# A change to a kernel

A Trainium2 kernel in Tile. Each change is traced through the code before it is run; then its result is given, and at the end why.

## The inputs

From the reference program:

~~~python
D_MODEL = 1024
BATCH = 1
SEQ = 2048
DEPTH = 1
DEC_BATCH = 1
DEC_SEQ = 2048
PAST_LEN = 128
HEAD_DIM = 64
N_HEADS = 8
N_KV_HEADS = 2
Q_PER_KV = N_HEADS // N_KV_HEADS
ATTN_WIDTH = N_HEADS * HEAD_DIM
KV_WIDTH = N_KV_HEADS * HEAD_DIM
N_FGROUPS = 8
FGROUP_DIM = 64
F_WIDTH = N_FGROUPS * FGROUP_DIM
MIX_WIDTH = ATTN_WIDTH + F_WIDTH
IN_WIDTH = ATTN_WIDTH + 2 * KV_WIDTH + ATTN_WIDTH + F_WIDTH + F_WIDTH
PLE_DIM = 256
GRID_W = 64
Q_BLOCK = 128
ROPE_THETA = 10000.0
EPS = 1e-6
kernel_name = "hybrid_gqa_fnet_encoder"
_drawn_inputs = setup_inputs
def setup_inputs(seed: int = 0) -> dict:
    key = jax.random.key(seed)
    ks = jax.random.split(key, 16)
    f32 = jnp.float32
    nrm = lambda k, shape, s: jax.random.normal(k, shape, f32) * s
    return {
        "x_prompt": nrm(ks[0], (BATCH, SEQ, D_MODEL), 1.0),
        "x_sample": nrm(ks[1], (DEC_BATCH, DEC_SEQ, D_MODEL), 1.0),
        "p_prompt": nrm(ks[2], (DEPTH, BATCH, SEQ, PLE_DIM), 1.0),
        "p_sample": nrm(ks[3], (DEPTH, DEC_BATCH, DEC_SEQ, PLE_DIM), 1.0),
        "g_norm": 1.0 + nrm(ks[4], (DEPTH, D_MODEL), 0.02),
        "w_in": nrm(ks[5], (DEPTH, D_MODEL, IN_WIDTH), D_MODEL ** -0.5),
        "g_q": 1.0 + nrm(ks[6], (DEPTH, HEAD_DIM), 0.02),
        "g_k": 1.0 + nrm(ks[7], (DEPTH, HEAD_DIM), 0.02),
        "w_fmix": nrm(ks[8], (DEPTH, N_FGROUPS, FGROUP_DIM, FGROUP_DIM), FGROUP_DIM ** -0.5),
        "w_out": nrm(ks[9], (DEPTH, MIX_WIDTH, D_MODEL), MIX_WIDTH ** -0.5),
        "g_ple": 1.0 + nrm(ks[10], (DEPTH, D_MODEL), 0.02),
        "w_ple_gate": nrm(ks[11], (DEPTH, D_MODEL, D_MODEL), D_MODEL ** -0.5),
        "w_ple": nrm(ks[12], (DEPTH, PLE_DIM, D_MODEL), PLE_DIM ** -0.5),
        "g_final": 1.0 + nrm(ks[13], (D_MODEL,), 0.02),
    }
def setup_inputs(seed=0):
    import zlib
    import numpy as np
    out = dict(_drawn_inputs(seed))
    spreads = {}
    factors = {'g_norm': 7.738,
     'g_q': 8.0,
     'g_k': 8.0,
     'g_ple': 64.0,
     'g_final': 7.503,
     'p_prompt': 2.987,
     'p_sample': 2.979,
     'w_ple_gate': 4.461,
     'w_ple': 2.982}
    for name, (base, spread) in spreads.items():
        noise = np.random.default_rng([zlib.crc32(name.encode()), seed]).standard_normal(out[name].shape)
        drawn = base * np.exp(spread * noise) if base else spread * noise
        out[name] = __import__('jax').numpy.asarray(drawn.astype(out[name].dtype))
    for name, factor in factors.items():
        out[name] = (out[name] * factor).astype(out[name].dtype)
    return out
~~~

## The kernel

This version passes the check below. Parts that the changes do not touch are left out, as marked.

~~~python
import math
from contextlib import ExitStack
import numpy as np
import concourse.bass as bass
import concourse.tile as tile
import concourse.bass_isa as bass_isa
from concourse import mybir
F32 = mybir.dt.float32
F16 = mybir.dt.float16
I32 = mybir.dt.int32
AF = mybir.ActivationFunctionType
ALU = mybir.AluOpType
AX = mybir.AxisListType
PSUM = bass.MemoryType.PSUM
SEQ = 2048
DM = 1024
NT = 16
# ... lines 18 to 20 left out
W_EXP = 14
QK_EXP = 9
V_SC = 2.0 ** -18
K_ONE = 2.0 ** 12
CAP = 5.0
# ... lines 26 to 32 stand in the diff
FP = 2
RATE = 1.15
FIRST, SLOW = 30, 0.85
# ... lines 36 to 40 left out
_E = mybir.EngineType
ALL = {_E.PE, _E.Activation, _E.DVE, _E.Pool, _E.SP}
# ... lines 43 to 56 left out
def shape_constants():
    f = np.float32
    order = token_order()
    inv = (f(10000.0) ** (-np.arange(16, dtype=f) / f(16))).astype(f)
# ... lines 61 to 81 left out
        mm = 128 - m if conj else m
        i, slot = (0, 1) if mm == 64 else (groups[g].index(mm), 0)
# ... lines 84 to 105 left out
    sc = 1.0 / math.sqrt(2048 * 64)
    m12 = np.stack([np.cos(a), np.sin(a)], 1) * sc
    m12 = np.concatenate([m12, m12], -1)
    ident = np.eye(128)
    return dict(
        c_rope=np.ascontiguousarray(rope),
# ... lines 112 to 114 left out
        c_m12=np.ascontiguousarray(m12.astype(f)),
        c_ident=ident.astype(f),
    )
class Build:
    def __init__(self, ctx, tc, a, y):
# ... lines 120 to 122 left out
        ep = ctx.enter_context
        self.const = ep(tc.tile_pool(name="const", bufs=1))
        self.st = ep(tc.tile_pool(name="st", bufs=2))
        self.psF = ep(tc.tile_pool(name="psF", bufs=3, space=PSUM))
# ... lines 127 to 133 stand in the diff
        self.kTd = [d(f"kTd{s}", (2, 128, NT, 2, 128), F16) for s in range(2)]
        self.vd = [d(f"vd{s}", (2, 128, NT, 64), F32) for s in range(2)]
        self.gd = [d(f"gd{s}", (128, NT, 512), F32) for s in range(2)]
# ... lines 137 to 143 stand in the diff
        self.nx += 1
        if self.psX is not None and self.nx % 8 < 5:
            return self.psX.tile([128, 512], F32, name="ps_x")
        return self.psF.tile([128, 512], F32, name="ps_f")
    def defer(self, fn, first=False):
        if self.dq is None:
# ... lines 150 to 155 left out
        (self.d1 if first else self.dq).append(go)
# ... lines 157 to 168 left out
        for _ in range(min(n, len(self.slow))):
# ... lines 170 to 180 left out
    def after(self, ticket, more=0):
        while self.dq is not None and (ticket[0] is None or self.nflush <= ticket[0] + more):
            yield None
    def keep(self, name, shape, dt=F32):
        return self.const.tile(shape, dt, name=name, tag=name)
    def rsqrt(self, x, n, u="", e=None, st=None):
        st = st or self.st
        e = e or self.nc.vector
        tl = lambda m: st.tile([128, n], F32, name=f"rs{u}{n}_{m}", tag=f"rs{u}{n}_{m}", bufs=2)
# ... lines 190 to 208 left out
    def pow2(self, name, m, exp):
        nc, st = self.nc, self.st
        mm = st.tile([128, 1], F32, name="p2_mm")
        nc.gpsimd.partition_all_reduce(mm[:], m, 128, bass_isa.ReduceOp.max)
        return self.pow2_all(name, mm, exp)
    def pow2_all(self, name, mm, exp):
# ... lines 215 to 219 left out
        s = self.keep(name + "_s", [128, 1])
        i = self.keep(name + "_i", [128, 1])
# ... lines 222 to 225 left out
    def scaled(self, name, ap, f):
        t = self.keep(name, [128, 1])
        self.nc.vector.tensor_scalar(out=t[:], in0=ap, scalar1=f, scalar2=None, op0=ALU.mult)
        return t
    def mul1(self, name, a, b):
# ... lines 231 to 252 stand in the diff
                m2 = st.tile([128, 8], F32, name="w_m2")
                nc.vector.tensor_tensor(out=m2[:], in0=mx[:], in1=g[:], op=ALU.mult)
                mx = m2
            m1 = st.tile([128, 1], F32, name="w_m1")
            nc.vector.tensor_reduce(out=m1[:], in_=mx[:], op=ALU.max, axis=AX.X, apply_absolute_value=True)
            mm = st.tile([128, 1], F32, name="p2_mm")
            nc.gpsimd.partition_all_reduce(mm[:], m1[:], 128, bass_isa.ReduceOp.max)
            yield 0.0
            s, i = self.pow2_all("w_" + name, mm, W_EXP)
            self.sc[name] = i
            if g is not None:
                gs = st.tile([128, 8], F32, name="w_gs")
                nc.vector.tensor_scalar(out=gs[:], in0=g[:], scalar1=s[:], scalar2=None, op0=ALU.mult)
# ... lines 266 to 279 stand in the diff
        def load(j):
            if j < 2 * nk:
                sl[j] = pool.tile([128, 512], F32, name="w_st", tag="w2k", bufs=self.nw2k)
                nc.sync.dma_start(sl[j][:, :cols], src[j % nk * 128:(j % nk + 1) * 128, :])
        for j in range(ahead):
            load(j)
            yield
        mx = st.tile([128, 8], F32, name="w_mx")
        for k in range(nk):
            load(k + ahead)
            self.defer(lambda w=sl.pop(k), k=k: nc.vector.tensor_reduce(
                out=mx[:, k:k + 1], in_=w[:, :cols], op=ALU.max, axis=AX.X, apply_absolute_value=True))
            yield
        f = [None] * nk
        def scale():
# ... lines 295 to 322 left out
        src = [self.a[n].rearrange("a o (t r) d -> r (a o t) d", t=NT) for n in ("p_prompt", "p_sample")]
        self.ptd = nc.dram_tensor("ptd", (2 * NT, 128, 4, 128), F16, kind="Internal").ap()
        self.pb = self.keep("pb", [128, 2 * NT])
        tl = {}
        def load(i):
            if i < NT:
                tl[i] = pool.tile([128, 2, 256], F32, name="p_in", tag="w2k", bufs=self.nw2k)
                j = 2 * i % NT
                nc.sync.dma_start(tl[i][:], src[2 * i // NT][:, j:j + 2, :])
# ... lines 332 to 357 left out
    def mm(self, ps, lhs, rhs, n=512, ks=8):
        i = 0
        for k in range(ks):
            for ia, ib in SPLIT3:
                self.nc.tensor.matmul(ps, lhs(ia, k), rhs(ib, k), start=(i == 0), stop=(i == 3 * ks - 1))
                i += 1
            if k + 1 < ks:
                yield 3 * n / 2400
        yield 3 * n / 2400
    def load_dft1x(self, pool, dma):
        self.dft1x = pool.tile([128, 2, 128], F32, name="dft1x", bufs=1)
        for i in range(2):
            dma(self.dft1x[:, i], self.a["c_dft1"][i])
    def setup(self, tmp):
        nc, a = self.nc, self.a
        self.gn = self.keep("gn", [128, 8])
        self.gp = self.keep("gp", [128, 8])
        nc.gpsimd.dma_start(self.gn[:], a["g_norm"].rearrange("o (k p) -> p (o k)", p=128))
        nc.gpsimd.dma_start(self.gp[:], a["g_ple"].rearrange("o (k p) -> p (o k)", p=128))
        self.gb = {}
# ... lines 378 to 389 stand in the diff
        nc.gpsimd.dma_start(self.ident[:], a["c_ident"])
    def setup2(self, tmp):
        nc, a, st = self.nc, self.a, self.st
        self.gqk = []
        for n in ("g_q", "g_k"):
            gb = self.gb[n]
            m = st.tile([128, 1], F32, name="g_m")
            nc.vector.tensor_reduce(out=m[:], in_=gb[:], op=ALU.max, axis=AX.X, apply_absolute_value=True)
            s, i = self.pow2_all(n, m, QK_EXP)
            self.sc[n] = i
            ns = self.scaled(n + "_n", s[:], -1.0)
            t = tmp.tile([128, 128], F32, name=n + "_t")
            nc.vector.tensor_scalar(out=t[:, :64], in0=gb[:], scalar1=s[:], scalar2=None, op0=ALU.mult)
            for d in range(4):
                src = d ^ 1
# ... lines 405 to 421 stand in the diff
            self.inv(n)
        for n in ("q", "kv"):
            t = self.mul1("sq_" + n, self.sc["inv_" + n][:], self.sc["inv_" + n][:])
            self.sc["ms_" + n] = self.scaled("ms_" + n, t[:], 1.0 / HD)
        t = self.mul1("qk_i", self.sc["g_q"][:], self.sc["g_k"][:])
        self.sc["s_scale"] = self.scaled("s_scale", t[:], HD ** -0.5)
# ... lines 428 to 438 stand in the diff
    def scales3(self):
        for n in ("pg0", "pg1"):
            self.sc["h_" + n] = self.scaled("h_" + n, self.sc[n][:], 0.5 / U_SC)
        for n in ("wp0", "wp1"):
            h = self.scaled("h_" + n, self.sc[n][:], 0.5 * 2.0 ** -W_EXP)
            self.sc["p_" + n] = self.keep("p_" + n, [128, 2 * NT])
            self.nc.vector.tensor_scalar(out=self.sc["p_" + n][:], in0=self.pb[:], scalar1=h[:], scalar2=None,
                                         op0=ALU.mult)
# ... lines 447 to 467 stand in the diff
                nc.sync.dma_start(x[:], self.xrow(s, c * CH + tt))
                X.setdefault(i, []).append(x)
        def sq_u(i):
            SU[i] = st.tile([128, CH], F32, name="n_su", bufs=3)
            for tt in range(CH):
                j = P.tile([128, 2 * DM], F16, name="jk", tag="sq", bufs=1)
                nc.scalar.activation(j[:, :DM], X[i][tt][:], AF.Square, accum_out=SU[i][:, tt:tt + 1])
        def square_z(i):
            sq = P.tile([128, CH, 10, 64], F32, name="sq", tag="sq", bufs=1)
            nc.scalar.activation(sq[:], Z[i][0][:], AF.Square)
            return sq
        def newton(iq, iu, sq):
            ms = P.tile([128, 11 * CH], F32, name="n_ms", bufs=2)
            q, u = ms[:, :10 * CH].rearrange("p (t h) -> p t h", t=CH), ms[:, 10 * CH:]
            if sq is not None:
                ss = P.tile([128, CH, 10], F32, name="q_ss", bufs=2)
                nc.vector.tensor_reduce(out=ss[:], in_=sq[:], op=ALU.add, axis=AX.X)
                for m, sl, _, _ in heads:
                    nc.vector.tensor_scalar(out=q[:, :, sl], in0=ss[:, :, sl], scalar1=self.sc["ms_" + m][:],
                                            scalar2=EPS, op0=ALU.mult, op1=ALU.add)
            else:
                nc.vector.memset(ms[:, :10 * CH], 1.0)
            if iu is not None:
                nc.vector.tensor_scalar(out=u, in0=SU.pop(iu)[:], scalar1=1.0 / DM / U_SC ** 2,
                                        scalar2=EPS / U_SC ** 2, op0=ALU.mult, op1=ALU.add)
            else:
                nc.vector.memset(u, 1.0)
            r = self.rsqrt(ms[:], 11 * CH, "q", st=P)
            if iu is not None:
                R[iu] = r[:, 10 * CH:]
            if sq is not None:
                rq = r[:, :10 * CH].rearrange("p (t h) -> p t h", t=CH)
                rs = P.tile([128, CH, 10], F32, name="q_rs", bufs=2)
                for m, sl, _, _ in heads:
                    nc.vector.tensor_scalar(out=rs[:, :, sl], in0=rq[:, :, sl], scalar1=self.sc["inv_" + m][:],
                                            scalar2=None, op0=ALU.mult)
                return rs
        def hi_u(i):
            HL[i] = []
            for tt in range(CH):
                hl = PU.tile([128, 2, DM], F16, name="hl", bufs=2)
                nc.scalar.activation(hl[:, 0, :], X[i][tt][:], AF.Copy, scale=R[i][:, tt:tt + 1])
                HL[i].append(hl)
        def lo_u(i, tt):
            s, c = steps[i]
            if tt == 0:
                U[i] = P.tile([128, CH, 2, 8, 128], F16, name="uc", bufs=3)
            uc = U[i]
            hl = HL[i][tt]
            nc.vector.scalar_tensor_tensor(out=hl[:, 1, :], in0=X[i][tt][:], scalar=R[i][:, tt:tt + 1],
                                           in1=hl[:, 0, :], op0=ALU.mult, op1=ALU.subtract)
            self.transpose_hl(hl, uc[:, tt])
            if tt == 1:
                del X[i], HL[i], R[i]
        def mm_q(i, tt):
# ... lines 523 to 528 stand in the diff
            if tt == 0:
# ... lines 530 to 540 stand in the diff
            def late():
                nc.vector.tensor_reduce(out=self.vmax[s][:, t:t + 1], in_=pkv[:, 128:256], op=ALU.max, axis=AX.X,
                                        apply_absolute_value=True)
                stores_next.append(lambda: nc.sync.dma_start(
# ... lines 545 to 550 stand in the diff
            T1[i] = t1 = P.tile([128, CH, 10, 64], F32, name="t1", bufs=2)
            rt = RT[i]
            for _, sl, nh, g in heads:
                nc.gpsimd.tensor_tensor(out=t1[:, :, sl, :], in0=qn[:, :, sl, :],
                                        in1=rt[:, g, :, 0:64].unsqueeze(2).to_broadcast([128, CH, nh, 64]),
                                        op=ALU.mult)
            del Z[i]
        def rope_q(i):
            qn, t1, rt = QN.pop(i), T1[i], RT.pop(i)
            t2 = P.tile([128, CH, 10, 64], F32, name="t2", bufs=1)
            r5 = lambda ap: ap.rearrange("p h (a b c) -> p h a b c", a=2, b=2)
            for _, sl, nh, g in heads:
# ... lines 563 to 570 left out
        def hi_q(i):
            t1 = T1[i]
# ... lines 573 to 580 left out
        def lo_q(i):
            s, c = steps[i]
            t1 = T1.pop(i)
            qs, ks = QS.pop(i)
            nc.vector.tensor_tensor(out=qs[:, :, :, 1, :], in0=t1[:, :, 0:8, :], in1=qs[:, :, :, 0, :], op=ALU.subtract)
            for tt in range(CH):
# ... lines 587 to 597 left out
                stores_next.append(st_)
        def sweep_part(us):
            while us > 0 and sweeps:
                try:
                    us -= next(sweeps[0])
                    if done:
                        done.append(True)
                        if len(done) % NBF == 0:
# ... lines 606 to 617 stand in the diff
            if ok(i - 1):
                load_rope(i - 1)
            stores, stores_next = stores_next, []
            for f in stores:
                f()
            del stores[:]
            if ok(i + 3):
                sq_u(i + 3)
            sq = square_z(i - 1) if ok(i - 1) else None
            if ok(i - 1):
                VL.pop((i - 1, 1))()
# ... lines 629 to 632 left out
            rs = None
            if ok(i - 1) or ok(i + 2):
                rs = newton(i - 1 if ok(i - 1) else None, i + 2 if ok(i + 2) else None, sq)
# ... lines 636 to 642 stand in the diff
                hi_u(i + 2)
                for tt in range(CH):
                    lo_u(i + 2, tt)
            if ok(i + 4):
                load_x(i + 4, 1)
            if ok(i - 2):
# ... lines 649 to 658 stand in the diff
                self.drain(bg)
                for f in stores_next:
                    f()
# ... lines 662 to 697 stand in the diff
    def sweep_f(self, s, c, uc, pool, W):
# ... lines 699 to 723 stand in the diff
        w2k = lambda n, k=512: pool.tile([128, 512], F32, name=n, tag="w2k", bufs=self.nw2k)
        n = CH * 128
        for r in range(4):
            ps = self.bank()
            yield from self.mm(ps[:, :n], lambda b, k: W["ga"][:, b, k, r * 128:(r + 1) * 128],
                               lambda b, k: uc[:, :, b, k, :], n)
            gt = w2k("gat")
            def more(r=r, gt=gt):
                nc.vector.tensor_reduce(out=self.tmax[s][:, c * 4 + r:c * 4 + r + 1], in_=gt[:, :n], op=ALU.max,
                                        axis=AX.X, apply_absolute_value=True)
                nc.gpsimd.dma_start(self.agd[s][1, r * 128:(r + 1) * 128, c * n:(c + 1) * n], gt[:, :n])
            self.silu2(gt[:, :n], ps[:, :n], self.sc["h_ga"], w2k("th"), more)
# ... lines 736 to 742 left out
    def fourier2(self, s, pool, hook=lambda: None):
        nc = self.nc
        w2k = lambda n: pool.tile([128, 512], F32, name=n, tag="w2k", bufs=self.nw2k)
# ... lines 746 to 772 left out
        def mix(t, fT, fx):
# ... lines 774 to 786 left out
            def both():
                for y in range(2):
                    nc.vector.tensor_tensor(out=fo[y][:], in0=ps[:], in1=fo[1][:],
                                            op=ALU.subtract if y else ALU.add)
                    nc.gpsimd.tensor_tensor(out=fo[y][:], in0=fo[y][:], in1=GF.pop((t, y))[:], op=ALU.mult)
            def fin():
                for y in range(2):
                    nc.vector.tensor_reduce(out=self.fmax[s][:, 2 * t + y:2 * t + y + 1], in_=fo[y][:], op=ALU.max,
                                            axis=AX.X, apply_absolute_value=True)
# ... lines 796 to 801 left out
        nc.sync.dma_start(cx[:], self.a["c_dft2x"])
        for t in range(FP):
# ... lines 804 to 810 stand in the diff
            g, c = [G.pop((t, i)) for i in range(2)], C.pop(t)
            fT = pool.tile([128, 4, 2, 128], F32, name="fT", bufs=2)
            fx = None
            for i in range(2):
                ps = self.bank()
# ... lines 816 to 818 left out
                nc.scalar.activation(fT[:, :, :, 64 * i:64 * i + 64], ps[:].rearrange("p (r y d) -> p r y d", r=4, y=2),
                                     AF.Copy, scale=self.sc["h_gf"][:])
# ... lines 821 to 823 left out
                u = next(prev, None)
                if u is not None:
                    yield u
            if t == 0:
                fx = pool.tile([128, 4, 128], F32, name="fx", bufs=1)
                ps = self.bank()
# ... lines 830 to 832 left out
                nc.scalar.activation(fx[:], ps[:].rearrange("p (r d) -> p r d", r=4), AF.Copy,
                                     scale=self.sc["h_gf"][:])
                yield 0.86
# ... lines 836 to 850 stand in the diff
            a, b = [[(s, kv, t) for t in range(NT)] for kv in range(2)]
            head, tail = (a[:LAG], []) if s else ([], b[NT - LAG:])
            a, b = a[len(head):], b[:NT - len(tail)]
            mix = sorted([((i + 0.5) / len(a), 0, x) for i, x in enumerate(a)] +
                         [((i + 0.5) / len(b) + 1e-3, 1, x) for i, x in enumerate(b)])
            units += head + [x for _, _, x in mix] + tail
        return units
    def attention(self, kvp):
# ... lines 859 to 862 left out
        kt, vt, Q, P, O, MX, ACC, AT, M4 = {}, {}, {}, {}, {}, {}, {}, {}, {}
# ... lines 864 to 872 left out
        def load_q(u):
            s, kv, t = units[u]
            q1, q2 = [(pool if u > 1 else kvp).tile([128, 4, 128], F16, name=f"q{b}" if u > 1 else f"q{b}_0",
                                                    bufs=3 if u > 1 else 2) for b in (1, 2)]
            src = self.qTd[s][t][:, 4 * kv:4 * kv + 4, :]
# ... lines 878 to 880 left out
        def scores(u, j):
            s, kv, t = units[u]
            q1, q2 = Q[u]
            P[u, j] = p = pool.tile([128, 2, 512], F32, name="p32", bufs=P32)
# ... lines 885 to 944 left out
            at = pool.tile([128, 2, 128], F32, name="at", bufs=2)
# ... lines 946 to 1013 left out
        mm = st.tile([128, 4], F32, name="mx4r")
# ... lines 1015 to 1022 left out
        sc, inv = self.pow2_all(f"mix{s}", b, W_EXP)
# ... lines 1024 to 1026 left out
        sc = []
        yield from self.after(self.defer(lambda: sc.append(self.mix_max(s))), 1)
        yield from self.after(self.defer(lambda: out.append(self.mix_scale(s, sc[0]))))
    def outp(self, pool0, ow, open_pool):
# ... lines 1031 to 1033 left out
        X, M, PT, HT, IN, TK, TM = ({} for _ in range(7))
        ok = lambda t: 0 <= t < N2
        def load(t):
            ag = pool0.tile([128, 3, 4, 128], F32, name="ag", bufs=1)
            IN[t] = ag
            d = self.agd[t // NT].rearrange("a (k p) c -> a p k c", p=128)[:, :, :, t % NT * 128:(t % NT + 1) * 128]
            return [
                lambda: nc.sync.dma_start(ag[:, 0], d[0]),
                lambda: nc.sync.dma_start(ag[:, 2], d[1]),
                lambda: nc.sync.dma_start(ag[:, 1].rearrange("p k q -> p (k q)"), self.fod[t // NT][t % NT]),
                *[lambda: None] * PAD,
                lambda: TM.update({t: self.defer(lambda: nc.gpsimd.tensor_tensor(
                    out=ag[:, 0], in0=ag[:, 0], in1=ag[:, 2], op=ALU.mult))}),
            ]
        def load_x(t):
            X[t] = pool.tile([128, DM], F32, name="h", bufs=4)
            nc.sync.dma_start(X[t][:], self.xrow(t // NT, t % NT))
# ... lines 1051 to 1095 left out
                sq = pool.tile([128, DM], F16, name="sq", bufs=1)[:]
# ... lines 1097 to 1143 left out
        first = load(0)
# ... lines 1145 to 1155 left out
        for t in range(N2 + 2):
# ... lines 1157 to 1172 left out
            if ok(t - 1):
                yield from along(out3(t - 1, 0), pr)
            if ok(t):
                yield from self.after(TK[t])
# ... lines 1177 to 1181 left out
                    t4 = out4(t - 2, r)
                yield us
            if ok(t - 1):
# ... lines 1185 to 1190 stand in the diff
                yield from self.after(t3)
                load_x(t + 1)
                yield from pr
                yield from self.after(tm.pop())
    def drain(self, g):
        for _ in g:
            pass
    def interleave(self, att, fill, total, steps):
        budget, done, n, live = 0.0, 0.0, float(steps), True
        self.dq = []
        for share in att:
            if n > 0:
                budget += max(total - done - budget, 0.0) / n * share
# ... lines 1204 to 1219 left out
    def run(self):
        nc, tc, a = self.nc, self.tc, self.a
        w_in = a["w_in"][0]
        cols = dict(q=(0, 512), kv=(512, 768), ga=(768, 1280), f=(1280, 1792), gf=(1792, 2304))
        pool = lambda n, b=1, **k: tc.tile_pool(name=n, bufs=b, reuse_waits="tile", **k)
        w_stack = ExitStack()
        with pool("psA", 5, space=PSUM) as self.psX, pool("A", side="right") as A:
            with pool("A1", side="right") as A1:
                u_stack = ExitStack()
                AU = u_stack.enter_context(pool("AU", side="right"))
                def early():
                    u_stack.close()
# ... lines 1232 to 1268 stand in the diff
                        yield from self.weight_far(f"wo{n}", a["w_out"][0][:, c], 512, None, A1)
# ... lines 1270 to 1284 stand in the diff
        self.psO = att_stack.enter_context(pool("psO", 1, space=PSUM))
        fill_stack = ExitStack()
        def att():
            yield self.atts.send(AP)
            yield from self.atts
        def fill():
            self.nw2k = NW
            C0 = fill_stack.enter_context(pool("C0", side="right"))
            with pool("B", side="right") as B:
                self.bd = B.tile([128, 2, 4, 128], F32, name="bd")
                nc.sync.dma_start(self.bd[:], self.bdd)
# ... lines 1296 to 1298 left out
                        w = pool.tile([128, 2, 8, 512], F16, name="w_" + n, tag="w16")
# ... lines 1300 to 1302 left out
                wl = [lambda n=n, k=k, p=p: wload(n, k, p)
                      for n, p in (("wo0", WP), ("wo1", WP), ("pg0", WP1), ("pg1", WP)) for k in range(4)]
                self.WF.clear()
                def hook(n=1):
                    for _ in range(n):
                        if wl:
                            wl.pop(0)()
                yield from self.fourier2(0, B, hook)
                out, go = self.outp(C0, ow, lambda: fill_stack.enter_context(pool("C", side="right"))), None
                for us in self.fourier2(1, B, hook):
                    go = go or next(out)
                    yield us
                hook(16)
            while not go:
# ... lines 1317 to 1323 stand in the diff
        att_stack.close()
        with pool("psD", 5, space=PSUM) as self.psX:
            self.drain(f)
        fill_stack.close()
        w_stack.close()
    def out_consts(self, pool):
# ... lines 1330 to 1332 left out
        return (wp, gfin), [lambda n=n: nc.sync.dma_start(wp[n][:], self.wd[f"wp{n}"]) for n in range(2)] + [
            lambda: nc.sync.dma_start(gfin[:], a["g_final"].rearrange("(o d) -> o d", o=1).to_broadcast([128, DM]))]
_INS = ["x_prompt", "x_sample", "p_prompt", "p_sample", "g_norm", "w_in", "g_q", "g_k", "w_fmix", "w_out",
# ... lines 1336 to 1340 left out
def arrange(inputs):
    order = token_order().reshape(-1)
    src = {n: np.ascontiguousarray(inputs[n]) for n in _INS}
    for n in ("x_prompt", "x_sample", "p_prompt", "p_sample"):
        src[n] = np.ascontiguousarray(src[n][..., order, :])
# ... lines 1346 to 1351 left out
def kernel(**inputs):
# ... lines 1353 to 1356 left out
    src = arrange(inputs)
# ... lines 1358 to 1365 left out
~~~

## The check

Each version is built for the chip and then run in the instruction-level simulator with its race detector on. The run must end, and the outputs must be finite and agree with the reference within bounds. A version can fail by a data race, a semaphore race, a deadlock, NaN or inf, wrong values, a read of memory that it has not written, or a refusal by the build. The simulator fills memory that was never written with NaN and refuses most reads of bytes that still belong to an earlier tile. Tile gives a tile its slot at its first write; tiles of one tag take their slots in the order in which the code first writes them, while other ready work may be reordered; a deadlock over slots is found when the kernel is built. The race detector takes semaphore waits and drains, with what follows from them, as order. Queue order serves between TensorE's matmuls and transposes, except in the row-tile case below; on another engine it does not order a compute instruction's write after an earlier compute instruction's read, whatever the distance. It also counts as data races, when nothing orders them, two engines on one PSUM bank and 32-partition quadrant, reads included; two matmuls from different row tiles of one tiling mode into one bank and quadrant; and two Pool instructions in which different Q7 cores both read or both write the same 16 partitions, the cores being counted from each operand's start partition. A wait on an engine's compute instruction covers its earlier compute instructions. Most reads of SBUF or PSUM bytes last written under another tensor's name are refused, padding included.

## Change 1, to the kernel above

~~~diff
--- before.py
+++ after.py
@@ -26,7 +26,6 @@
 FILL = 755.0
 AHEAD = 13
 PVG = 4
-NBG = 20
 NBF = 5
 NW = 14
 AH = 2
@@ -127,7 +126,7 @@
         self.psX, self.nx = None, 0
         self.dq, self.d1, self.nflush, self.bg = None, [], 0, iter(())
         self.slow, self.passed, self.step = [], set(), 0
-        self.nw2k = 9
+        self.nw2k = 10
         self.sc = {}
         d = lambda n, s, t: nc.dram_tensor(n, s, t, kind="Internal").ap()
         self.qTd = [d(f"qTd{s}", (NT, 128, 8, 128), F16) for s in range(2)]
@@ -137,7 +136,6 @@
         self.gfd = [d(f"gfd{s}", (NT, 128, 512), F32) for s in range(2)]
         self.fod = [d(f"fod{s}", (NT, 128, 512), F32) for s in range(2)]
         self.agd = [d(f"agd{s}", (2, 512, SEQ), F32) for s in range(2)]
-        self.roped = d("roped", (128, 2, NT, 128), F32)
         self.bdd = d("bdd", (128, 2, 4, 128), F32)
         self.wd = {}
     def bank(self):
@@ -231,22 +229,21 @@
         t = self.keep(name, [128, 1])
         self.nc.vector.tensor_tensor(out=t[:], in0=a, in1=b, op=ALU.mult)
         return t
-    def weights(self, blocks, pool, tag, bufs):
+    def weights(self, blocks, stage, ahead):
         nc, st = self.nc, self.st
         sl = {}
-        def load(b, k):
-            if b < len(blocks):
-                _, src, cols, _, _ = blocks[b]
-                w = pool.tile([128, 512], F32, name="w_st", tag=tag, bufs=bufs)
-                nc.sync.dma_start(w[:, :cols], src[k * 128:(k + 1) * 128, :])
-                sl[b, k] = w
-        for k in range(8):
-            load(0, k)
-        yield 0.0
+        def load(i):
+            if i < 8 * len(blocks):
+                _, src, cols, _, _ = blocks[i // 8]
+                sl[i] = stage(i % 8, cols)
+                nc.sync.dma_start(sl[i], src[i % 8 * 128:(i % 8 + 1) * 128, :])
+        for i in range(ahead):
+            load(i)
+            yield "loaded" if i == 7 else 0.0
         for b, (name, src, cols, g, dest) in enumerate(blocks):
             mx = st.tile([128, 8], F32, name="w_mx")
             for k in range(8):
-                nc.vector.tensor_reduce(out=mx[:, k:k + 1], in_=sl[b, k][:, :cols], op=ALU.max, axis=AX.X,
+                nc.vector.tensor_reduce(out=mx[:, k:k + 1], in_=sl[8 * b + k], op=ALU.max, axis=AX.X,
                                         apply_absolute_value=True)
                 yield 0.0
             if g is not None:
@@ -266,14 +263,14 @@
             dest = dest()
             yield 0.0
             for k in range(8):
-                w = sl.pop((b, k))
+                w = sl.pop(8 * b + k)
                 f = gs[:, k:k + 1] if g is not None else s[:]
-                nc.scalar.activation(dest[:, 0, k, :], w[:, :cols], AF.Copy, scale=f)
-                nc.vector.scalar_tensor_tensor(out=dest[:, 1, k, :], in0=w[:, :cols], scalar=f, in1=dest[:, 0, k, :],
+                nc.scalar.activation(dest[:, 0, k, :], w, AF.Copy, scale=f)
+                nc.vector.scalar_tensor_tensor(out=dest[:, 1, k, :], in0=w, scalar=f, in1=dest[:, 0, k, :],
                                                op0=ALU.mult, op1=ALU.subtract)
                 del w
-                load(b + 1, k)
-                yield 0.0
+                load(8 * b + k + ahead)
+                yield "split" if k == 7 else 0.0
     def weight_far(self, name, src, cols, g, pool):
         nc, st = self.nc, self.st
         sl, ahead, nk = {}, AH, src.shape[0] // 128
@@ -378,12 +375,6 @@
         for n in ("g_q", "g_k"):
             self.gb[n] = tmp.tile([128, 64], F32, name="b_" + n)
             nc.gpsimd.dma_start(self.gb[n][:], a[n].to_broadcast([128, 64]))
-        self.m12 = tmp.tile([64, 2, 128], F32, name="m12")
-        nc.gpsimd.dma_start(self.m12[:], a["c_m12"])
-        self.wfm = tmp.tile([64, 8, 64], F32, name="wfm")
-        nc.gpsimd.dma_start(self.wfm[:], a["w_fmix"].rearrange("o g c d -> c (o g) d"))
-        self.bd0 = tmp.tile([128, 2, 4, 128], F32, name="bd0")
-        nc.gpsimd.memset(self.bd0[:], 0.0)
         self.dft1 = self.keep("dft1", [128, 128])
         nc.gpsimd.dma_start(self.dft1[:], a["c_dft1"][2])
         self.ident = self.keep("ident", [128, 128])
@@ -405,17 +396,27 @@
                 nc.vector.tensor_scalar(out=t[:, 64 + 16 * d:80 + 16 * d], in0=gb[:, 16 * src:16 * src + 16],
                                         scalar1=(ns if d % 2 == 0 else s)[:], scalar2=None, op0=ALU.mult)
             self.gqk.append(t)
-        m12, wf, bd = self.m12, self.wfm, self.bd0
+        self.tmax = [self.keep(f"tmax{s}", [128, 32]) for s in range(2)]
+        self.vmax = [self.keep(f"vmax{s}", [128, 16]) for s in range(2)]
+        self.fmax = [self.keep(f"fmax{s}", [128, 16]) for s in range(2)]
+    def channel_map(self, pool):
+        nc, a = self.nc, self.a
+        tl = lambda n, *s: pool.tile(list(s), F32, name=n, tag="w2k", bufs=self.nw2k)
+        m12, wf, bd = tl("m12", 64, 2, 128), tl("wfm", 64, 8, 64), [tl("bd", 128, 4, 128) for _ in range(2)]
+        nc.sync.dma_start(m12[:], a["c_m12"])
+        nc.sync.dma_start(wf[:], a["w_fmix"].rearrange("o g c d -> c (o g) d"))
+        for v in range(2):
+            nc.gpsimd.memset(bd[v][:], 0.0)
+        for _ in range(4):
+            yield
         for v in range(2):
             ps = self.bank()
             nc.tensor.matmul(ps[:], m12[:, v, :], wf[:].rearrange("c g d -> c (g d)"), start=True, stop=True)
             pv = ps[:].rearrange("p (r e d) -> p r e d", e=2, d=64)
-            nc.vector.tensor_copy(bd[0:64, v, :, 0:64], pv[0:64, :, 0, :])
-            nc.vector.tensor_copy(bd[64:128, v, :, 64:128], pv[64:128, :, 1, :])
-        nc.sync.dma_start(self.bdd, bd[:])
-        self.tmax = [self.keep(f"tmax{s}", [128, 32]) for s in range(2)]
-        self.vmax = [self.keep(f"vmax{s}", [128, 16]) for s in range(2)]
-        self.fmax = [self.keep(f"fmax{s}", [128, 16]) for s in range(2)]
+            nc.vector.tensor_copy(bd[v][0:64, :, 0:64], pv[0:64, :, 0, :])
+            nc.vector.tensor_copy(bd[v][64:128, :, 64:128], pv[64:128, :, 1, :])
+            yield
+            nc.sync.dma_start(self.bdd[:, v], bd[v][:])
     def scales(self):
         st = self.st
         for n in ("q", "kv"):
@@ -428,11 +429,14 @@
         self.sc["s_nscale"] = self.scaled("s_nscale", t[:], -(HD ** -0.5))
     def inv(self, n):
         self.sc["inv_" + n] = self.scaled("inv_" + n, self.sc[n][:], 1.0 / U_SC)
-    def scales2(self):
-        for n in ("ga", "f", "gf"):
-            self.inv(n)
-        for n in ("ga", "gf"):
-            self.sc["h_" + n] = self.scaled("h_" + n, self.sc["inv_" + n][:], 0.5)
+    def scale_f(self):
+        self.inv("f")
+    def scale_gf(self):
+        self.inv("gf")
+        self.sc["h_gf"] = self.scaled("h_gf", self.sc["inv_gf"][:], 0.5)
+    def scale_ga(self):
+        self.inv("ga")
+        self.sc["h_ga"] = self.scaled("h_ga", self.sc["inv_ga"][:], 0.5)
         t = self.mul1("va_i", self.sc["inv_kv"][:], self.sc["h_ga"][:])
         self.sc["a_bound"] = t
         self.sc["a_scale"] = self.scaled("a_scale", t[:], 1.0 / V_SC)
@@ -447,21 +451,25 @@
     def xrow(self, s, t):
         v = self.a["x_prompt" if s == 0 else "x_sample"]
         return v.rearrange("o (t r) d -> t (o r) d", t=NT)[t]
-    def project(self, P, PU, W, early):
+    def project(self, P, PU, W, early, wkv, wq, bg, mid):
         nc, st = self.nc, self.st
         CH, NC = 2, NT // 2
         order = [0] * NC + [1] * NC
         steps = [(s, order[:i].count(s)) for i, s in enumerate(order)]
         n = len(steps)
         v3 = lambda ap: ap.rearrange("p (h d) -> p h d", d=64)
-        X, SU, R, HL, U, Z, QN, T1, QS, VL, RT, PQ = ({} for _ in range(12))
+        X, SU, R, HL, U, Z, QN, T1, QS, VL, RT, PQ, PK = ({} for _ in range(13))
         stores, stores_next = [], []
         ok = lambda j: j is not None and 0 <= j < n
         heads = (("q", slice(0, 8), 8, 0), ("kv", slice(8, 10), 2, 1))
         def load_rope(i):
             c = steps[i][1]
             RT[i] = P.tile([128, 2, CH, 128], F32, name="rt", bufs=2)
-            nc.sync.dma_start(RT[i][:], self.roped[:, :, c * CH:(c + 1) * CH, :])
+            nc.sync.dma_start(RT[i][:, 1], self.a["c_rope"][c * CH:(c + 1) * CH].rearrange("t p d -> p t d"))
+        def rope_tables(i):
+            for g in range(2):
+                nc.gpsimd.tensor_tensor(out=RT[i][:, g], in0=RT[i][:, 1], op=ALU.mult,
+                                        in1=self.gqk[g][:].unsqueeze(1).to_broadcast([128, CH, 128]))
         def load_x(i, tt):
                 s, c = steps[i]
                 x = PU.tile([128, DM], F32, name="x", bufs=5)
@@ -523,6 +531,11 @@
             PQ[i, tt] = self.bank()
             uc = U[i]
             self.drain(self.mm(PQ[i, tt][:], lambda b, k: uc[:, tt, b, k, :], lambda b, k: W["q"][:, b, k, :]))
+        def mm_kv(i, tt):
+            PK[i, tt] = self.bank()
+            uc = U[i]
+            self.drain(self.mm(PK[i, tt][:, :256], lambda b, k: uc[:, tt, b, k, :], lambda b, k: W["kv"][:, b, k, :],
+                               256))
         def mm_tile(i, tt):
             s, c = steps[i]
             t = c * CH + tt
@@ -530,11 +543,10 @@
                 Z[i] = (P.tile([128, CH, 10, 64], F32, name="z", bufs=2),
                         P.tile([128, CH, 2, 64], F32, name="vs", bufs=2))
             z, vs = Z[i]
-            uc = U[i]
             if (i, tt) not in PQ:
                 mm_q(i, tt)
-            pq, pkv = PQ.pop((i, tt)), self.bank()
-            self.drain(self.mm(pkv[:, :256], lambda b, k: uc[:, tt, b, k, :], lambda b, k: W["kv"][:, b, k, :], 256))
+                mm_kv(i, tt)
+            pq, pkv = PQ.pop((i, tt)), PK.pop((i, tt))
             nc.scalar.activation(z[:, tt, 0:8, :], v3(pq[:]), AF.Copy)
             nc.scalar.activation(z[:, tt, 8:10, :], v3(pkv[:, 0:128]), AF.Copy)
             nc.scalar.activation(vs[:, tt], v3(pkv[:, 128:256]), AF.Copy, scale=V_SC)
@@ -545,6 +557,7 @@
                     self.vd[s][:, :, t, :].rearrange("v p d -> p v d"), vs[:, tt]))
             VL[i, tt] = late
         def norm_q(i, rs):
+            rope_tables(i)
             QN[i] = qn = P.tile([128, CH, 10, 64], F32, name="qn", bufs=1)
             nc.gpsimd.tensor_tensor(out=qn[:], in0=Z[i][0][:], in1=rs[:].unsqueeze(3).to_broadcast([128, CH, 10, 64]),
                                     op=ALU.mult)
@@ -606,12 +619,21 @@
                             next(bg, None)
                 except StopIteration:
                     del sweeps[0]
-        def weights_part():
-            for _ in range(NBG):
-                if not done:
-                    done.extend([True] * (next(bg) is True))
         sweeps, done = [], []
-        def iteration(i, bg):
+        def append(i):
+            sweeps.append(self.sweep_chunk(*steps[i], U.pop(i), P, self.WF))
+        def make_u(i, iq=None):
+            sq = square_z(iq) if iq is not None else None
+            rs = newton(iq, i, sq)
+            hi_u(i)
+            for tt in range(CH):
+                lo_u(i, tt)
+            if iq is not None:
+                norm_q(iq, rs)
+        def until(g, word):
+            while next(g) != word:
+                pass
+        def iteration(i):
             nonlocal stores, stores_next
             if ok(i + 4):
                 load_x(i + 4, 0)
@@ -636,7 +658,6 @@
             if ok(i):
                 mm_tile(i, 0)
             sweep_part(1000.0 if i < n else (10.0, 8.0, 7.0, 100.0)[i - n])
-            weights_part()
             if ok(i - 1):
                 norm_q(i - 1, rs)
             if ok(i + 2):
@@ -649,10 +670,9 @@
                 hi_q(i - 2)
             if ok(i):
                 VL.pop((i, 0))()
-            weights_part()
             if ok(i):
                 mm_tile(i, 1)
-                sweeps.append(self.sweep_chunk(*steps[i], U.pop(i), P, self.WF))
+                append(i)
             if i == n - 3:
                 early()
             if i == n + 3:
@@ -662,36 +682,65 @@
                 del stores_next[:]
         for tt in range(CH):
             load_x(0, tt)
-        yield
+        until(wkv, "loaded")
+        for _ in range(2):
+            next(wq)
         sq_u(0)
+        newton(None, 0, None)
+        hi_u(0)
+        for _ in range(3):
+            next(wkv)
+        for tt in range(CH):
+            lo_u(0, tt)
+        until(wq, "loaded")
+        until(wkv, "split")
+        until(bg, "loaded")
         for tt in range(CH):
             load_x(1, tt)
-        yield
-        newton(None, 0, None)
-        hi_u(0)
         for tt in range(CH):
-            yield
-            lo_u(0, tt)
+            mm_kv(0, tt)
+        until(wq, "split")
+        for tt in range(CH):
+            mm_q(0, tt)
+        mid()
+        for tt in range(CH):
+            mm_tile(0, tt)
+        VL.pop((0, 0))()
+        append(0)
+        until(bg, "split")
+        sweep_part(10.0)
+        sq_u(1)
+        make_u(1)
         load_x(2, 0)
         load_x(2, 1)
         load_x(3, 0)
-        yield
+        load_rope(0)
+        until(bg, "split")
+        for f in stores_next:
+            f()
+        del stores_next[:]
         for tt in range(CH):
-            mm_q(0, tt)
-        sq_u(1)
-        newton(None, 1, None)
-        hi_u(1)
-        lo_u(1, 0)
-        yield
+            mm_tile(1, tt)
+        VL.pop((0, 1))()
+        sweep_part(11.9)
+        VL.pop((1, 0))()
+        sq_u(2)
         load_x(3, 1)
-        lo_u(1, 1)
-        sq_u(2)
-        yield
-        bg = yield
-        for i in range(n + 4):
-            while i == 1 and not done:
-                done.extend([True] * (next(bg) is True))
-            iteration(i, bg)
+        until(bg, "split")
+        next(bg)
+        done.append(True)
+        sweep_part(1000.0)
+        append(1)
+        make_u(2, 0)
+        load_x(4, 0)
+        load_x(4, 1)
+        sq_u(3)
+        make_u(3)
+        load_x(5, 0)
+        load_x(5, 1)
+        sq_u(4)
+        for i in range(2, n + 4):
+            iteration(i)
     def sweep_chunk(self, s, c, uc, pool, W):
         yield from self.sweep_f(s, c, uc, pool, W)
         yield from self.sweep_ga(s, c, uc, pool, W)
@@ -699,25 +748,28 @@
         nc = self.nc
         CH = 2
         w2k = lambda n, k=512: pool.tile([128, 512], F32, name=n, tag="w2k", bufs=self.nw2k)
+        F = {}
+        def first(tt):
+            t = c * CH + tt
+            pf = self.bank()
+            nc.tensor.matmul(pf[:], self.dft1[:] if t % 8 else self.dft1x[:, t // 8], F.pop(tt)[:], start=True, stop=True)
+            ge = w2k("ge")
+            nc.scalar.activation(ge[:], pf[:], AF.Copy)
+            nc.gpsimd.dma_start(self.gd[s][:, t, :], ge[:])
+            return 0.86
+        for tt in range(CH):
+            ps = self.bank()
+            yield from self.mm(ps[:], lambda b, k: uc[:, tt, b, k, :], lambda b, k: W["f"][:, b, k, :])
+            F[tt] = w2k("ft")
+            nc.scalar.activation(F[tt][:], ps[:], AF.Copy, scale=self.sc["inv_f"][:])
         for tt in range(CH):
             t = c * CH + tt
-            lhs = lambda b, k: uc[:, tt, b, k, :]
-            dft1 = self.dft1[:] if t % 8 else self.dft1x[:, t // 8]
             ps = self.bank()
-            yield from self.mm(ps[:], lhs, lambda b, k: W["f"][:, b, k, :])
-            ft = w2k("ft")
-            nc.scalar.activation(ft[:], ps[:], AF.Copy, scale=self.sc["inv_f"][:])
-            ps = self.bank()
-            yield from self.mm(ps[:], lhs, lambda b, k: W["gf"][:, b, k, :])
+            yield from self.mm(ps[:], lambda b, k: uc[:, tt, b, k, :], lambda b, k: W["gf"][:, b, k, :])
             gt = w2k("gt")
             self.silu2(gt[:], ps[:], self.sc["h_gf"], w2k("th"),
                        lambda t=t, gt=gt: nc.gpsimd.dma_start(self.gfd[s][t], gt[:]))
-            pf = self.bank()
-            nc.tensor.matmul(pf[:], dft1, ft[:], start=True, stop=True)
-            yield 0.86
-            ge = w2k("ge")
-            nc.scalar.activation(ge[:], pf[:], AF.Copy)
-            nc.gpsimd.dma_start(self.gd[s][:, t, :], ge[:])
+            yield first(tt)
     def sweep_ga(self, s, c, uc, pool, W):
         nc = self.nc
         CH = 2
@@ -804,7 +856,8 @@
             loads(t)
         while todo:
             todo.pop(0)()
-            yield 0.0
+        for _ in range(3):
+            yield None
         prev = iter(())
         for t in range(8):
             loads(t + FP)
@@ -836,15 +889,6 @@
             prev = mix(t, fT, fx)
         yield from prev
         yield from self.after(self.tick, 1)
-    def rope_tables(self, pool):
-        nc = self.nc
-        tab = pool.tile([128, NT, 128], F32, name="rope1")
-        nc.gpsimd.dma_start(tab[:], self.a["c_rope"].rearrange("t p d -> p t d"))
-        for i in range(2):
-            g = tab if i else pool.tile([128, NT, 128], F32, name="rope0")
-            nc.gpsimd.tensor_tensor(out=g[:], in0=tab[:], in1=self.gqk[i][:].unsqueeze(1).to_broadcast([128, NT, 128]),
-                                    op=ALU.mult)
-            nc.gpsimd.dma_start(self.roped[:, i], g[:])
     def unit_order(self):
         units = []
         for s in range(2):
@@ -1185,6 +1229,9 @@
                 PT.pop(t - 1)
                 HT.pop(t - 1)
                 tf = TK[t - 1]
+            if t == 0:
+                for _ in range(4):
+                    yield None
             if ok(t):
                 tk = out2(t, q)
             if ok(t + 1):
@@ -1232,37 +1279,44 @@
                     KV = w_stack.enter_context(pool("kv"))
                     self.atts = self.attention(KV)
                     next(self.atts)
-                    self.WP1 = w_stack.enter_context(pool("wts1"))
                 W, self.WF = {}, {}
                 block = lambda n, d: (n, w_in[:, cols[n][0]:cols[n][1]], cols[n][1] - cols[n][0], self.gn, d)
                 for n in ("q", "kv"):
                     W[n] = A.tile([128, 2, 8, cols[n][1] - cols[n][0]], F16, name="wr_" + n)
                 manual = tc.manual_schedule(engines=ALL)
                 manual.__enter__()
-                with pool("A0") as A0:
-                    self.setup(A0)
-                    self.load_dft1x(A1, nc.gpsimd.dma_start)
-                    pj = self.project(A1, AU, W, early)
-                    wq = self.weights([block(n, lambda n=n: W[n]) for n in ("q", "kv")], A0, "w_st", 14)
-                    for p, w in ((1, 1), (1, 2), (1, 3), (1, 4), (1, 9), (1, 9), (1, 9)):
-                        for _ in range(p):
-                            next(pj)
-                        for _ in range(w):
-                            next(wq)
-                    self.drain(wq)
-                    self.setup2(A0)
-                    self.rope_tables(A0)
-                    self.scales()
-                next(pj)
+                self.setup(A1)
+                self.load_dft1x(A1, nc.gpsimd.dma_start)
                 WP = w_stack.enter_context(pool("wts", 3))
+                held = {}
+                def places(tags, m):
+                    def stage(k, cols):
+                        if k % m == 0:
+                            tag, n = tags[k // m]
+                            held[tag, k // m] = A1.tile([128, m, cols], F32, name="w_" + tag, tag=tag, bufs=n)
+                        t = held[tags[k // m][0], k // m]
+                        if k % m == m - 1:
+                            del held[tags[k // m][0], k // m]
+                        return t[:, k % m, :]
+                    return stage
+                def stage(k, cols):
+                    return A1.tile([128, 512], F32, name="w_st", tag="w2k", bufs=self.nw2k)[:, :cols]
                 def wtile(n):
                     def go():
                         self.WF[n] = WP.tile([128, 2, 8, 512], F16, name="w_" + n, tag="w16")
                         return self.WF[n]
                     return go
+                wkv = self.weights([block("kv", lambda: W["kv"])], places([("qn", 1), ("t2", 1)], 4), 8)
+                wq = self.weights([block("q", lambda: W["q"])], places([("z", 2), ("z", 2), ("t1", 2), ("t1", 2)], 2), 8)
+                def mid():
+                    self.setup2(A1)
+                    self.scales()
                 def rest():
-                    yield from self.weights([block(n, wtile(n)) for n in ("f", "gf", "ga")], A1, "w2k", self.nw2k)
-                    self.scales2()
+                    names = iter((self.scale_f, self.scale_gf, self.scale_ga))
+                    for x in self.weights([block(n, wtile(n)) for n in ("f", "gf", "ga")], stage, self.nw2k):
+                        if x == "split":
+                            next(names)()
+                        yield x
                     yield True
                     for n in range(2):
                         c = slice(n * 512, (n + 1) * 512)
@@ -1270,15 +1324,13 @@
                         yield from self.weight_far(f"pg{n}", a["w_ple_gate"][0][:, c], 512, self.gp, A1)
                         yield from self.weight_far(f"wp{n}", a["w_ple"][0][:, c], 512, None, A1)
                     yield from self.embed_rows(A1)
+                    yield from self.channel_map(A1)
                     self.scales3()
-                try:
-                    pj.send(rest())
-                except StopIteration:
-                    pass
+                self.project(A1, AU, W, early, wkv, wq, rest(), mid)
                 manual.__exit__(None, None, None)
         self.psX = None
         att_stack = ExitStack()
-        WP1 = self.WP1
+        WP1 = w_stack.enter_context(pool("wts1"))
         AP = att_stack.enter_context(pool("att"))
         self.psS = att_stack.enter_context(pool("psS", 2, space=PSUM))
         self.psM = att_stack.enter_context(pool("psM", 1, space=PSUM))
@@ -1317,7 +1369,7 @@
                 yield None
                 go = next(out)
             yield from out
-        with tc.manual_schedule(engines={_E.PE, _E.Activation, _E.DVE}):
+        with tc.manual_schedule(engines={_E.PE, _E.Activation, _E.DVE, _E.SP}):
             f = fill()
             self.interleave(att(), f, FILL, 8 * 64 * (PVG - 1) // PVG * (1 + RATE) / 2 + AHEAD + 7 * RATE)
         self.step = 10 ** 9
~~~

### Trace

1. The hunks, in order.
   - `NBG` goes; `nw2k` rises 9 to 10; the DRAM tensor `roped` goes.
   - `weights` takes `stage` and `ahead`, and yields "loaded" and "split".
   - `m12`, `wfm` and `bd0` move from `setup` to `channel_map`, in tag `w2k`. `scales2` splits into three.
   - `project` is a plain function with a hand-written prologue. `load_rope` reads `c_rope`; `rope_tables(i)` fills `RT[i]`.
   - `sweep_f` is reordered. `fourier2` and `outp` yield `None`.
   - `run` drops pool `A0`, stages kv/q weights in tags `qn`, `t2`, `z`, `t1`, opens `wts1` later, and adds SP to the second manual schedule.

2. `weights` indices. With `ahead` 8, one block: loads 0..7, "loaded" at i=7. The split loop calls `load(8*b+k+8)`, which `i < 8*len(blocks)` rejects. With `ahead`=10 and three blocks: loads 0..9; i=8 and i=9 belong to block 1. In block 0, k=0 loads 10, and k=7 loads 17. Block 1 needs 8..15 for its maxima: present. Ten `w2k` slots hold 8..17 after block 0 splits. Thus, after "split" of f, all ten `w2k` slots hold weights of gf and two of ga.

3. Does a sweep then ask for a `w2k` slot while all ten hold weights? After `until(bg, "split")` the prologue runs `sweep_part(10.0)`. Per `mm` of k=8, n=512, each unit is 3*512/2400 = 0.64, 8 units = 5.12. `sweep_f` first does two f products: 10.24. After 5.12 from tt=0, resumption allocates `F[0]` from `w2k`, writing it by activation. This is the twelfth-plus first write of the tag: the slots are those of loads 8..17, of which load 8 frees only when gf splits. gf's split instructions come later in code.

4. Is that a deadlock? `ft` writes after load 17 in tag order, and needs the slot of the oldest tile, load 8. Load 8's readers are gf's max reduce and gf's split (ACT and DVE), issued after `ft` on ACT under a manual schedule with `ALL` engines. The resumption count matters, so `sweep_part` is run by hand: `while us > 0 and sweeps: us -= next(sweeps[0])`. us=10; eight yields of 0.64 bring it to 4.88; the ninth `next` runs the activation into `F[0]`, then the first k of the second product. So `ft` tile 0 is requested in this call.

5. The slot count at that point is recounted. At the "split" yield with k=7 of block 0, `load(8*0+7+10)` = `load(17)` has run before the yield. Loads so far: 0..17, 18 tiles. f's split released 0..7. Live: 8..17, ten tiles in ten slots. `F[0]` is the nineteenth tile. But `stage` calls `A1.tile(..., tag="w2k", bufs=self.nw2k)` and `nw2k` is 10 here; `self.nw2k = NW` is set only in `fill()`. So no free slot appears to exist when `F[0]` is first written.

6. Does anything else lower the count? `dest = dest()` uses pool `wts`, tag `w16`. `del w` merely drops Python references. `rest()` forwards values without skipping: `if x == "split": next(names)(); yield x`. `until(bg, "loaded")` consumes to i=7, after which `next` continues loads 8 and 9. Loading of 10..17 is inside the split loop, before each yield. So ten are held.

7. Is each tile's release tied to an instruction later than `F[0]`'s write on its own engine? gf's split reads load 8 by `nc.scalar.activation(dest[:, 0, k, :], w, ...)`, on ACT. `F[0]`'s write is `nc.scalar.activation(F[tt][:], ps[:], ...)`, also ACT, issued earlier. With ACT in `manual_schedule(engines=ALL)` the order of the code holds by its name. ACT would wait on load 8's release, and that release waits on ACT behind it.

8. The budget is tested against the constant: 10.0 lies just below 10.24, the two f products. That number looks chosen so that the sweep stops at the end of the second f product. Sixteen units of 0.64 reach 10.24: after 15 units us = 0.4 > 0, the sixteenth runs, us = -0.24, stop. So the second activation (`F[1]`) is not requested, but `F[0]` is. A design holding one `ft` needs one free slot. The next call, `sweep_part(11.9)`, follows `until(bg, "split")` for gf.

9. The unit model depends on `mm`: `if k + 1 < ks: yield 3*n/2400` and a final `yield 3*n/2400`; eight yields in all, the last being delivered before the caller resumes. The resumption after the eighth is the ninth `next`. Step 4 stands. After gf's split, loads 18..23 were made (k=0..5; 24 and 25 rejected), so live weights then are eight of ga (16..23), leaving two slots: `F[0]` and `F[1]`. That matches 11.9: `F[1]`, then gf tt=0's 5.12, then 5.12 of tt=1 only after `gt` and `th`. The second call: ninth `next` from gf's product would allocate `gt` and `th`, needing slots three and four.

10. Run 11.9 by hand: `F[1]` is written; eight units bring us to 6.78; the next `next` takes `gt`, `th`, and `first(0)` with `ge`, returning 0.86: us 5.92; then eight of tt=1 gf give 0.80; one more takes `gt`, `th`, `ge`: us -0.06. So 11.9 covers all of gf: 0.86+0.86+10.24 = 11.96. With ga's eight held, two slots serve `ft`0, `ft`1, then `th` and `gt`. `th`, written before `gt`, needs a slot; `ft`0's reader, the `first(0)` matmul, comes after `silu2` in code. That is a second blockage: tile `th` waits on `ft`0, whose release is the PE matmul `first(0)`, or on ga's split. The matmul is on PE, ahead of nothing that waits on `gt`, but its `ge` is written after. Whether PE proceeds is possible, since `first`'s bank is free; then `ft`0's slot feeds `th`. This one can close, whereas step 7's cannot in that way.

11. Could step 7 be escaped likewise? The oldest tiles 8..17 each need gf or ga ACT splits, all later on ACT than `F[0]`. Not by another engine. One doubt remains: load order in the tag. Loads 8..17 are DMAs on SP, earlier in code than `F[0]`, so they take slots first. They are unconditional.

12. Remaining places. `rope_tables`: g=0 reads `RT[i][:, 1]` and writes plane 0; g=1 works in place afterwards; both on Pool with the same partitions. `norm_q(0)` follows `load_rope(0)`; `load_rope(1)` is in iteration 2. `channel_map`: `bd[v]` is fully memset before the partial copies, and `bdd` halves are stored separately. `m12` and `wfm` are 64 partitions against 64: legal. `places` for qn asks for [128, 4, 256] F32, 4096 bytes, below qn's 5120; q's [128, 2, 512] is 4096 below z's 5120.
    - PSUM: `mm_kv` two banks, `mm_q` two, of eight: fits.

13. Weighing: the first fault met is the `F[0]` write for chunk 0, with the ten `w2k` slots held by weight tiles whose last ACT readers stand later in ACT's fixed order. It follows on every schedule that keeps ACT's code order, and is found at the build. The forecast is a deadlock over slots; the doubt is whether the left-out part of `sweep_part` (`if done:` body aside, its printed lines leave the budget unchanged) or of the pool alters the count.

Verdict before the run: it deadlocks (chance of passing: 16 in 100).

### Result

The version deadlocked.

~~~text
DeadlockException: Deadlock detected!
Tile ft_517 (needed by I-518, InstActivation from kernel.py::764) is waiting for a slot of tag 'w2k' of pool 'A1' (bufs=10); all of that tag's slots are held by w_st_429, w_st_431, w_st_460, w_st_464, w_st_468, w_st_472, w_st_476, w_st_480, w_st_484, w_st_488.
If the tiles on a line above must be live at the same time, raise bufs= for their tag or give some of them another tag.
  line 1414, in kernel: with tile.TileContext(nc) as tc:
~~~

## Trying a fix

Steps 4 to 7 found it: `ft_517` is `F[0]`, and the ten `w_st` holders are loads 8 to 17. A repair can leave slots beside a full block: `ahead` 8, the least that `weights` allows, keeps eight. After gf's split, those and two `ft` tiles fill ten, so `sweep_part(11.9)` must stop before `gt`.

~~~diff
--- before.py
+++ after.py
@@ -723,5 +723,5 @@
             mm_tile(1, tt)
         VL.pop((0, 1))()
-        sweep_part(11.9)
+        sweep_part(5.0)
         VL.pop((1, 0))()
         sq_u(2)
@@ -1314,5 +1314,5 @@
                 def rest():
                     names = iter((self.scale_f, self.scale_gf, self.scale_ga))
-                    for x in self.weights([block(n, wtile(n)) for n in ("f", "gf", "ga")], stage, self.nw2k):
+                    for x in self.weights([block(n, wtile(n)) for n in ("f", "gf", "ga")], stage, 8):
                         if x == "split":
                             next(names)()
~~~

After f's split loads 8 to 15 hold eight slots, and `F[0]` takes the ninth. After gf's split loads 16 to 23 hold eight, and `F[1]` takes the tenth; budget 5.0 ends after eight units of 0.64, before `gt` is asked for. ga's split then frees eight. No space total grows. The risk is a second fault later in the new prologue or in the second manual schedule, which this early deadlock would have hidden. Chance of passing: 66 in 100.

The patched version passed the check.

The run confirms that the patched version builds and passes; it was not run on a chip. The patch cures the fault. It gives up two loads of prefetch and the sweep's work from `gt` on before ga's split. "must stop before `gt`" is not shown: by step 10, `first(0)` on TensorE can free a slot there. The budget 5.0 was not tested alone and may order more than needed. A larger `nw2k` up to 16 is alone no cure: `ahead` was `self.nw2k`, so the weights would fill the added slots too. Within that, it would leave room for `F[0]` only with `ahead` kept below it, for more SBUF.

## Why change 1 failed

The rule is in the message and the code: a tile needs a slot whose release does not stand behind its own first write on an ordered engine. Before the change `while i == 1 and not done` ran what `weights_part` had left of f, gf and ga before iteration 1, and the first sweep was appended only at the end of iteration 0. So no sweep asked for a `w2k` tile while the blocks f, gf and ga still held slots of that tag.

On a chip. The build stops while the instructions are being ordered, so no program exists and nothing reaches a chip.

The trace in hindsight. Step 5 decided it, and the message bears out its count. Step 7 supplied why no slot is released, resting on ScalarE keeping code order under `manual_schedule(engines=ALL)`.

One premise is false: step 13 speaks of a left-out part of `sweep_part`, but all its lines stand in the kernel and the diff. Step 3's loose "twelfth-plus" is narrowed by step 5 to the nineteenth tile.

The doubt in step 13 about the count of the pool's slots is settled by `bufs=10`. Step 10's second suspicion, `gt` and `th` beside ga's eight tiles, was not run: in the patched version the budget 5.0 ends that call before they are asked for, and ga's split comes first. Whether 11.9 would have closed with `ahead` 8 stays open.

To carry over. When prefetched tiles can fill a tag that other work shares, count those held at each point where that work first writes a tile, and see whether the release that this write needs itself waits for the write, by the order of the writer's engine or through other engines.
